# A change to a kernel

A Trainium2 kernel in Tile. Each change is traced through the code before it is run; then its result is given, and at the end why.

## The inputs

From the reference program:

~~~python
D_MODEL = 1024
BATCH = 1
SEQ = 512
DEPTH = 2
EPS = 1e-6
HG_HEADS = 4
HG_HEAD_DIM = 128
HG_DIM = HG_HEADS * HG_HEAD_DIM
GLA_HEADS = 4
GLA_DK = 64
GLA_DV = 128
GLA_KDIM = GLA_HEADS * GLA_DK
GLA_VDIM = GLA_HEADS * GLA_DV
GLA_RANK = 16
GLA_TAU = 16.0
LA_CHUNK = 64
NSA_HEADS = 8
NSA_KV_GROUPS = 2
NSA_REP = NSA_HEADS // NSA_KV_GROUPS
NSA_DH = 64
NSA_DIM = NSA_HEADS * NSA_DH
NSA_KV_DIM = NSA_KV_GROUPS * NSA_DH
CMP_STRIDE = 16
CMP_BLK = 2 * CMP_STRIDE
CMP_HID = 128
SLC_BLK = 64
N_SEL = 16
WIN = 512
Q_BLOCK = 128
ROPE_THETA = 500000.0
ROT_DIM = NSA_DH // 4
N_BRANCH = 3
FF_DIM = ((8 * D_MODEL // 3 + 255) // 256) * 256
IN_SPLITS = (HG_DIM, HG_DIM, HG_DIM, HG_DIM,
             GLA_KDIM, GLA_KDIM, GLA_VDIM, GLA_RANK, GLA_VDIM,
             NSA_DIM, NSA_KV_DIM, NSA_KV_DIM, NSA_KV_DIM, NSA_KV_DIM, NSA_KV_DIM, NSA_KV_DIM,
             3 * NSA_HEADS,
             N_BRANCH * D_MODEL)
IN_COLS = sum(IN_SPLITS)
_drawn_inputs = setup_inputs
def setup_inputs(seed: int = 0) -> dict:
    key = jax.random.key(seed)
    k = jax.random.split(key, 24)
    L, D = DEPTH, D_MODEL
    def nrm(kk, shape, scale):
        return jax.random.normal(kk, shape, jnp.float32) * scale
    def gain(kk, shape):
        return 1.0 + 0.02 * jax.random.normal(kk, shape, jnp.float32)
    return {
        'x': nrm(k[0], (BATCH, SEQ, D), 1.0),
        'norm1_g': gain(k[1], (L, D)),
        'w_in': nrm(k[2], (L, D, IN_COLS), D ** -0.5),
        'hg_lb': nrm(k[3], (L, HG_DIM), 0.5),
        'hg_norm_g': gain(k[4], (L, HG_DIM)),
        'gla_w2': nrm(k[5], (L, GLA_RANK, GLA_KDIM), GLA_RANK ** -0.5),
        'gla_b': nrm(k[6], (L, GLA_KDIM), 0.1),
        'gla_norm_g': gain(k[7], (L, GLA_VDIM)),
        'cmp_pos_k': nrm(k[8], (L, CMP_BLK, NSA_DH), 0.1),
        'cmp_pos_v': nrm(k[9], (L, CMP_BLK, NSA_DH), 0.1),
        'cmp_w1_k': nrm(k[10], (L, CMP_BLK * NSA_DH, CMP_HID), (CMP_BLK * NSA_DH) ** -0.5),
        'cmp_w2_k': nrm(k[11], (L, CMP_HID, NSA_DH), CMP_HID ** -0.5),
        'cmp_w1_v': nrm(k[12], (L, CMP_BLK * NSA_DH, CMP_HID), (CMP_BLK * NSA_DH) ** -0.5),
        'cmp_w2_v': nrm(k[13], (L, CMP_HID, NSA_DH), CMP_HID ** -0.5),
        'w_br_hg': nrm(k[14], (L, HG_DIM, D), HG_DIM ** -0.5),
        'w_br_gla': nrm(k[15], (L, GLA_VDIM, D), GLA_VDIM ** -0.5),
        'w_br_nsa': nrm(k[16], (L, NSA_DIM, D), NSA_DIM ** -0.5),
        'w_out': nrm(k[17], (L, D, D), D ** -0.5),
        'norm2_g': gain(k[18], (L, D)),
        'w_ffn_gate': nrm(k[19], (L, D, FF_DIM), D ** -0.5),
        'w_ffn_up': nrm(k[20], (L, D, FF_DIM), D ** -0.5),
        'w_ffn_down': nrm(k[21], (L, FF_DIM, D), FF_DIM ** -0.5),
        'final_norm_g': gain(k[22], (D,)),
    }
def setup_inputs(seed=0):
    import zlib
    import numpy as np
    out = dict(_drawn_inputs(seed))
    spreads = {}
    factors = {'hg_lb': 4.117,
     'hg_norm_g': 6.099,
     'gla_norm_g': 6.003,
     'cmp_pos_k': 45.945,
     'norm2_g': 2.836,
     'final_norm_g': 7.965,
     'cmp_pos_v': 5.005,
     'cmp_w1_k': 2.78,
     'cmp_w2_k': 2.839}
    for name, (base, spread) in spreads.items():
        noise = np.random.default_rng([zlib.crc32(name.encode()), seed]).standard_normal(out[name].shape)
        drawn = base * np.exp(spread * noise) if base else spread * noise
        out[name] = __import__('jax').numpy.asarray(drawn.astype(out[name].dtype))
    for name, factor in factors.items():
        out[name] = (out[name] * factor).astype(out[name].dtype)
    return out
~~~

## The kernel

This version passes the check below.

~~~python
from contextlib import ExitStack
import numpy as np
import concourse.bass as bass
import concourse.tile as tile
from concourse import mybir
F32 = mybir.dt.float32
F32R = mybir.dt.float32r
BF = mybir.dt.bfloat16
F16 = mybir.dt.float16
U8 = mybir.dt.uint8
AF = mybir.ActivationFunctionType
ALU = mybir.AluOpType
AX = mybir.AxisListType
MS = bass.MemoryType
P = 128
T = 512
NT = T // P
D = 1024
KD = D // P
DEPTH = 2
FF = 2816
NF = FF // P
EPS = 1e-6
LEVELS = (64, 32, 16, 8, 4, 2, 1)
NEG = -1e30
S14 = 2.0 ** 14
SPLITS = dict(hq=512, hf=512, hi=512, hog=512, gq=256, gk=256, gv=512, glr=16, gog=512,
              nq=512, nkc=128, nvc=128, nks=128, nvs=128, nkw=128, nvw=128, ngate=24, mgate=3072)
A_TILES = [("hq", 4), ("hf", 4), ("gk", 2), ("gq", 2), ("hog", 4), ("gog", 4), ("mgate", 24)]
N3 = 296
PIECES = {}
_at = 0
for _n, _c in A_TILES + [("hi", 4), ("gv", 4), ("n1", 4), ("n2", 4), ("wbr", 12), ("wout", 8),
                         ("gate", NF), ("up", NF), ("down", NF)]:
    PIECES[_n] = _at
    _at += _c
NPIECES = _at
SP = {}
_at = 0
for _n, _c in [("g1", 8), ("g2", 8), ("hgn", 4), ("glan", 4), ("glab", 2), ("posk", 16), ("posv", 16),
               ("l0", 4), ("l1", 4), ("w2k", 128), ("w2v", 64)]:
    SP[_n] = (_at, _c)
    _at += _c
NSP = _at
CF = {}
_at = 0
for _n, _c in [("ident", 128), ("causal", 128), ("cos", 32), ("sin", 32),
               ("cmpb", 128), ("cmp01", 128)]:
    CF[_n] = (_at, _c)
    _at += _c
NCF = _at
LAG1, LAG2 = 0, 0
PLAN = {"gla": (3, 1, 1, 1), "prep": (2,), "nsa": (2, 4, 6, 24)}
class Stream:
    def __init__(self, k, layer, first, per=8):
        self.k, self.layer, self.first, self.per = k, layer, first, per
        self.now, self.hl = -1, None
    def block(self, b):
        piece = b // self.per
        if piece != self.now:
            at = piece * self.per
            src = self.k.io["w"][self.layer, self.first + at // 8, :, at % 8 * P:at % 8 * P + self.per * P]
            self.now, self.hl = piece, self.k.weights(src, self.per * P)
        at = (b % self.per) * P
        return tuple(t[:, at:at + P] for t in self.hl)
class Kernel:
    def __init__(self, ctx, tc, io):
        self.tc, self.nc, self.io = tc, tc.nc, io
        self.cp = ctx.enter_context(tc.tile_pool(name="cp", bufs=1))
        self.sb = ctx.enter_context(tc.tile_pool(name="sb", bufs=1))
        self.pp = ctx.enter_context(tc.tile_pool(name="pp", bufs=1, space=MS.PSUM))
        self.dp = ctx.enter_context(tc.tile_pool(name="dp", bufs=1, space=MS.DRAM))
        self.uid = 0
        self.base = 0
        self.wcount = 0
        self.dense_last = None
        self.act_ins = []
        self.act_set = None
        self.act_name = None
        self.table("natural_log_exp_and_others")
    BUFS = dict(xt=1, xg=8, wraw=2, whi=2, wlo=2, y=16, nd=3, lq=8, ld=4, g=1, lr=2, w1=2, w2=2, w3=2,
                at=2, lv=2, v1=1, v2=1, v3=1, acc=1, rb=1, sc=1,
                mm=4, s=2, t=1, o=1)
    def name(self, tag):
        self.uid += 1
        return f"{tag}_{self.uid}"
    def st(self, tag, shape, dtype=F32):
        return self.sb.tile(shape, dtype, name=self.name(tag), tag=tag, bufs=self.BUFS.get(tag, 1))
    def pt(self, tag, shape, dtype=F32, label=""):
        return self.pp.tile(shape, dtype, name=self.name(tag + label), tag=tag, bufs=self.BUFS[tag])
    def hp(self, offset=6000):
        return self.tc.high_priority(offset=max(0, min(offset, self.tc.cur_priority - self.base)))
    def table(self, name):
        if name == self.act_name:
            return
        self.act_name = name
        ins = self.nc.scalar.preload_act_table_set(name)
        for i in self.act_ins:
            self.tc.add_manual_dep(ins.ins, i.name, mybir.DependencyInfo(
                mybir.DependencyClass.NoSync, mybir.DependencyReason.DATA), reason="table")
        self.act_ins = []
        self.act_set = ins.ins
    def act(self, out, in_, func, **kw):
        i = self.nc.scalar.activation(out, in_, func, **kw)
        if func not in (AF.Copy, AF.Identity, AF.Square):
            self.act_ins.append(i.ins)
            if self.act_set is not None:
                self.tc.add_manual_dep(i.ins, self.act_set.name, mybir.DependencyInfo(
                    mybir.DependencyClass.NoSync, mybir.DependencyReason.DATA), reason="table")
        return i
    def constants(self):
        nc, io = self.nc, self.io
        cf = self.cp.tile([P, NCF], F32, name="cf")
        nc.scalar.dma_start(cf, io["cf"])
        self.cf = {n: cf[:, a:a + c] for n, (a, c) in CF.items()}
        self.ident = self.cf["ident"]
        lm = self.cp.tile([P, 448], U8, name="lm")
        t = self.st("lq", [P, 448])
        nc.scalar.dma_start(t, io["lm"])
        nc.vector.tensor_copy(lm, t)
        self.lmask = lm.rearrange("p (l c) -> p l c", l=7)
        self.imask = self.cp.tile([P, P], U8, name="imask")
        nc.vector.tensor_copy(self.imask, self.ident)
        self.ident_b = self.cp.tile([P, P], BF, name="ident_b")
        nc.vector.tensor_copy(self.ident_b, self.ident)
        self.ident_h = self.cp.tile([P, P], F16, name="ident_h")
        nc.vector.tensor_copy(self.ident_h, self.ident)
        self.causal = self.cp.tile([P, P], BF, name="causal")
        nc.vector.tensor_copy(self.causal, self.cf["causal"])
        self.ones = self.cp.tile([P, P], F32, name="ones")
        nc.vector.memset(self.ones, 1.0)
        self.rmask = self.cp.tile([P, T], BF, name="rmask")
        nc.vector.memset(self.rmask, 1.0)
        nc.vector.memset(self.rmask.rearrange("p (c m) -> p c m", m=64)[:, :, 0:1], 0.0)
        self.eps = self.cp.tile([P, 1], F32, name="eps")
        nc.vector.memset(self.eps, EPS)
        self.one = self.ones[:, 0:1]
        self.tiny = self.cp.tile([P, 1], F32, name="tiny")
        nc.vector.memset(self.tiny, 1e-36)
        self.gf = self.cp.tile([P, 8], F32, name="gf")
        nc.scalar.dma_start(self.gf, io["gf"])
    def weights(self, src, n):
        nc = self.nc
        with self.hp():
            raw, hi, lo = (self.st(t, [P, n], d) for t, d in (("wraw", F32), ("whi", F32R), ("wlo", F32R)))
            nc.sync.dma_start(raw, src)
            nc.scalar.activation(hi, raw, AF.Copy)
            eng = nc.gpsimd if False else nc.vector
            self.wcount += 1
            eng.tensor_tensor(lo, raw, hi.bitcast(F32), op=ALU.subtract)
        return hi, lo
    def mm3(self, out, a, b, start, stop):
        mm = self.nc.tensor.matmul
        first = mm(out, a[0], b[0], start=start, stop=False)
        mm(out, a[0], b[1], start=False, stop=False)
        last = mm(out, a[1], b[0], start=False, stop=stop)
        if self.dense_last is not None:
            self.tc.add_manual_dep(first.ins, self.dense_last.name, mybir.DependencyInfo(
                mybir.DependencyClass.NoSync, mybir.DependencyReason.DATA), reason="dense order")
        self.dense_last = last.ins
    def split(self, hi, lo, x, scale=None):
        nc = self.nc
        nc.scalar.activation(hi, x, AF.Copy)
        nc.vector.tensor_tensor(lo, x, hi.bitcast(F32), op=ALU.subtract)
    def dense(self, stream, b0, rhs, label=""):
        return self.dense_many([(stream, b0)], rhs, label)[0]
    def dense_many(self, what, rhs, label=""):
        ps = [self.pt("mm", [P, T], label=label) for _ in what]
        n = len(rhs)
        for k in range(n):
            for p, (stream, b0) in zip(ps, what):
                self.mm3(p, stream.block(b0 + k), rhs[k], k == 0, k == n - 1)
        return ps
    def dense_t(self, pieces, xg, width, label=""):
        ps = [self.pt("mm", [P, T], label=label) for _ in range(NT)]
        k = 0
        for hi, lo in pieces:
            n = hi.shape[1] // width
            ki = [(c, i) for c in range(n) for i in range(NT)]
            if k + n == KD:
                ki = [(c, i) for i in range(NT) for c in range(n)]
            for c, i in ki:
                w = tuple(t[:, c * width:(c + 1) * width] for t in (hi, lo))
                x = tuple(t[:, i * P:(i + 1) * P] for t in xg[k + c])
                self.mm3(ps[i][:, :width], x, w, k + c == 0, k + c == KD - 1)
            k += n
        return ps
    def norm(self, x, g, tokens):
        nc = self.nc
        acc = self.st("og", [P, T])
        xg = []
        for k in range(KD):
            sq = acc if k == 0 else self.st("ld", [P, T])
            nc.scalar.activation(sq, x[:, k], AF.Square)
            if k:
                nc.vector.tensor_tensor(acc, acc, sq, op=ALU.add)
            t = self.st("xg", [P, 2, T], F32R)
            nc.scalar.activation(t[:, 0], x[:, k], AF.Copy, scale=g[:, k:k + 1])
            nc.vector.scalar_tensor_tensor(t[:, 1], x[:, k], g[:, k:k + 1], t[:, 0].bitcast(F32),
                                           op0=ALU.mult, op1=ALU.subtract)
            xg.append((t[:, 0], t[:, 1]))
        rb, rs = self.rstd(acc, tokens)
        return xg, rb, rs
    def rstd(self, acc, tokens):
        nc = self.nc
        with self.hp():
            ss = self.pt("t", [P, T])
            nc.tensor.matmul(ss, self.ones, acc, start=True, stop=True)
            rb = self.st("rb", [P, T])
            self.act(rb, ss, AF.Ln, scale=1.0 / D, bias=self.eps)
            self.act(rb, rb, AF.Exp, scale=-0.5)
            rs = None
            if tokens:
                ss = self.pt("t", [P, NT])
                for i in range(NT):
                    nc.tensor.matmul(ss[:, i:i + 1], acc[:, i * P:(i + 1) * P], self.one, start=True, stop=True)
                rs = self.st("rs", [P, NT])
                self.act(rs, ss, AF.Ln, scale=1.0 / D, bias=self.eps)
                self.act(rs, rs, AF.Exp, scale=-0.5)
        return rb, rs
    def logsig(self, out, x):
        nc = self.nc
        t = self.st("ld", [P, T])
        nc.vector.scalar_tensor_tensor(t, x, -1.0, x, op0=ALU.mult, op1=ALU.min)
        self.act(t, t, AF.Exp)
        self.act(t, t, AF.Ln, bias=self.one)
        nc.vector.scalar_tensor_tensor(out, x, 0.0, t, op0=ALU.min, op1=ALU.subtract)
    def hg_gates(self, l, h, K, B, x):
        nc = self.nc
        self.logsig(B, x)
        nc.vector.tensor_tensor(K, B, x, op=ALU.subtract)
        if l == 0:
            self.act(K, K, AF.Exp)
            return
        self.act(K, K, AF.Exp, bias=self.l1m[:, h:h + 1])
        nc.vector.tensor_scalar(B, B, self.ldiff[:, h:h + 1], None, op0=ALU.add)
        t = self.st("ld", [P, T])
        nc.vector.scalar_tensor_tensor(t, B, -1.0, B, op0=ALU.mult, op1=ALU.min)
        self.act(t, t, AF.Exp)
        self.act(t, t, AF.Ln, bias=self.one)
        nc.vector.scalar_tensor_tensor(B, B, 0.0, t, op0=ALU.max, op1=ALU.add)
        nc.vector.tensor_scalar(B, B, self.llb[:, h:h + 1], None, op0=ALU.add)
    def fit(self, xs, junk=None):
        nc = self.nc
        n = len(xs)
        acc = self.st("fa", [P, n])
        for i, x in enumerate(xs):
            nc.scalar.activation(self.st("w3", list(x.shape), BF) if junk is None else junk, x, AF.Square, accum_out=acc[:, i:i + 1])
        ps = self.pt("t", [P, n])
        nc.tensor.matmul(ps, self.ones, acc, start=True, stop=True)
        s = self.st("fs", [P, n])
        self.act(s, ps, AF.Ln, scale=S14 ** -2, bias=self.tiny)
        self.act(s, s, AF.Exp, scale=-0.5)
        inv = self.st("fi", [P, 1])
        if n == 2:
            nc.vector.tensor_tensor(inv, s[:, 0:1], s[:, 1:2], op=ALU.mult)
            nc.vector.reciprocal(inv, inv)
        else:
            nc.vector.reciprocal(inv, s)
        return s, inv
    def silu_to(self, out, x, s):
        nc = self.nc
        t = self.st("ld", [P, T])
        self.gate(t, x)
        nc.vector.scalar_tensor_tensor(out, x, s, t, op0=ALU.mult, op1=ALU.mult)
    def scan(self, B):
        self.nc.vector.tensor_tensor_scan(B, self.rmask, B, 0.0, op0=ALU.mult, op1=ALU.add)
    def attend(self, Q, K, B, heads, V, kc, done):
        nc, tc = self.nc, self.tc
        mm = nc.tensor.matmul
        ATs = []
        for _ in heads:
            at = self.st("at", [P, NT, T])
            nc.gpsimd.memset(at[:, :, 0:P], 0.0)
            ATs.append(at)
        prod = self.st("ld", [P, T])
        nc.vector.scalar_tensor_tensor(prod, Q, kc, K, op0=ALU.mult, op1=ALU.mult)
        for (p0, p1, _), at in zip(heads, ATs):
            ps = self.pt("s", [P, T])
            mm(ps, self.ones[p0:p1], prod[p0:p1], start=True, stop=True)
            nc.vector.copy_predicated(at[:, :, 0:P], self.imask[:, None].to_broadcast([P, NT, P]),
                                      ps.rearrange("p (j c) -> p j c", j=NT))
        pss = {}
        for li, L in enumerate(LEVELS):
            def halves(t):
                v = t.rearrange("p (g m) -> p g m", m=2 * L)
                return v[:, :, 0:L], v[:, :, L:]
            W = self.st("ld", [P, T])
            (wk, wq), (bk, bq) = halves(W), halves(B)
            ref = bk[:, :, L - 1:L].to_broadcast([P, T // (2 * L), L])
            nc.vector.tensor_tensor(wk, ref, bk, op=ALU.subtract)
            if L == 64:
                self.act(wk, wk, AF.Exp)
                self.act(wq, bq, AF.Exp)
            else:
                nc.vector.tensor_tensor(wq, bq, ref, op=ALU.subtract)
                self.act(W, W, AF.Exp)
            nc.vector.scalar_tensor_tensor(wk, wk, kc, halves(K)[0], op0=ALU.mult, op1=ALU.mult)
            nc.vector.tensor_tensor(wq, wq, halves(Q)[1], op=ALU.mult)
            w1, w2 = (self.st(f"w{n}", [P, T], F16) for n in (1, 2))
            nc.scalar.activation(w1, W, AF.Copy)
            nc.vector.tensor_tensor(w2, W, w1, op=ALU.subtract)
            for n, ((p0, p1, _), at) in enumerate(zip(heads, ATs)):
                if li % 2 == 0:
                    pss[n] = self.pt("s", [P, 2, NT, 64])
                ps = pss[n][:, li % 2]
                for j in range(NT):
                    a, b = [], []
                    for w in (w1, w2):
                        c = w[p0:p1, j * P:(j + 1) * P]
                        a.append(c)
                        b.append(c.rearrange("p (g m) -> p g m", m=2 * L)[:, :, L:])
                    for m, (x, y) in enumerate(((0, 1), (1, 0), (0, 0))):
                        mm(ps[:, j], a[x], b[y], start=m == 0, stop=m == 2)
                nc.vector.copy_predicated(
                    at[:, :, 0:P].rearrange("p j (g m) -> p j g m", m=2 * L)[:, :, :, L:],
                    self.lmask[:, li].rearrange("p (g m) -> p g m", m=L)[:, None].to_broadcast([P, NT, 64 // L, L]),
                    ps.rearrange("p j (g m) -> p j g m", m=L))
        v = B.rearrange("p (j c m) -> p j c m", c=2, m=64)
        s2 = self.st("s2", [P, NT])
        nc.vector.tensor_tensor(s2, v[:, :, 0, 63], v[:, :, 1, 63], op=ALU.add)
        e2 = self.st("e2", [P, NT])
        self.act(e2, s2, AF.Exp)
        Qt = self.st("ld", [P, T])
        q = Qt.rearrange("p (j c m) -> p j c m", c=2, m=64)
        nc.vector.tensor_tensor(q[:, 1:, 1], v[:, 1:, 1], v[:, 1:, 0, 63:64].to_broadcast([P, 3, 64]), op=ALU.add)
        nc.vector.tensor_copy(q[:, 1:, 0], v[:, 1:, 0])
        self.act(Qt[:, P:], Qt[:, P:], AF.Exp)
        nc.vector.tensor_tensor(Qt[:, 0:P], Qt[:, 3 * P:], Q[:, 3 * P:], op=ALU.mult)
        nc.vector.tensor_tensor(Qt[:, P:3 * P], Qt[:, P:3 * P], Q[:, P:3 * P], op=ALU.mult)
        nc.vector.tensor_scalar(Qt[:, 3 * P:], Qt[:, 0:P], e2[:, 2:3], None, op0=ALU.mult)
        Kt = self.st("lr", [P, T])
        k = Kt.rearrange("p (j c m) -> p j c m", c=2, m=64)
        nc.vector.tensor_tensor(k[:, 0:3, 1], v[:, 0:3, 1, 63:64].to_broadcast([P, 3, 64]), v[:, 0:3, 1], op=ALU.subtract)
        nc.vector.tensor_tensor(k[:, 0:3, 0], s2[:, 0:3, None].to_broadcast([P, 3, 64]), v[:, 0:3, 0], op=ALU.subtract)
        self.act(Kt[:, 0:3 * P], Kt[:, 0:3 * P], AF.Exp)
        nc.vector.tensor_tensor(Kt[:, 0:3 * P], Kt[:, 0:3 * P], K[:, 0:3 * P], op=ALU.mult)
        nc.vector.tensor_scalar(Kt[:, 3 * P:], Kt[:, 0:P], e2[:, 1:2], None, op0=ALU.mult)
        outs = []
        for (p0, p1, vc), at in zip(heads, ATs):
            def kt(n):
                return Kt[p0:p1, n * P:(n + 1) * P]
            ps = self.pt("s", [P, T])
            mm(ps[:, 0:P], kt(0), Qt[p0:p1, P:2 * P], start=True, stop=True)
            mm(ps[:, P:2 * P], kt(2), Qt[p0:p1, 0:P], start=True, stop=True)
            mm(ps[:, 2 * P:], kt(1), Qt[p0:p1, 2 * P:], start=True, stop=True)
            nc.scalar.activation(at[:, 0:3:2, P:2 * P], ps[:, 0:2 * P].rearrange("p (j c) -> p j c", j=2), AF.Copy, scale=kc)
            nc.scalar.activation(at[:, 1, P:3 * P], ps[:, 2 * P:], AF.Copy, scale=kc)
            ps = self.pt("s", [P, 2 * P])
            mm(ps, kt(3), Qt[p0:p1, 2 * P:], start=True, stop=True)
            nc.scalar.activation(at[:, 0, 2 * P:], ps, AF.Copy, scale=kc)
            o = self.pt("o", [P, T])
            for j in range(NT):
                mm(o[:, j * P:], V[:, j, vc * P:(vc + 1) * P], at[:, j, 0:T - j * P], start=j == 0, stop=j == NT - 1)
            outs.append(done(o, vc))
        return outs
    def finish(self, o, g, inv, kc, x, tag):
        nc = self.nc
        gi = self.st("gi", [P, 1])
        nc.vector.tensor_scalar(gi, inv, g, 1.0 / kc, op0=ALU.mult, op1=ALU.mult)
        sq = self.st("ld", [P, T])
        nc.scalar.activation(sq, o, AF.Square, scale=inv)
        ss = self.pt("t", [P, T])
        nc.tensor.matmul(ss, self.ones, sq, start=True, stop=True)
        t = self.st("ld", [P, T])
        nc.vector.tensor_scalar(t, x, -44.0, None, op0=ALU.max)
        self.act(t, t, AF.Exp, scale=-1.0)
        self.act(t, t, AF.Ln, bias=self.one)
        r = self.st("lr", [P, T])
        self.act(r, ss, AF.Ln, scale=kc ** -2 / P, bias=self.eps)
        nc.vector.scalar_tensor_tensor(t, r, 0.5, t, op0=ALU.mult, op1=ALU.add)
        self.act(t, t, AF.Exp, scale=-1.0)
        nc.vector.scalar_tensor_tensor(x, o, gi, x, op0=ALU.mult, op1=ALU.mult)
        nc.vector.tensor_tensor(x, x, t, op=ALU.mult)
        hi, lo = self.st(tag, [P, T], F32R), self.st(tag, [P, T], F32R)
        self.split(hi, lo, x)
        return hi, lo
    def evac(self, tag, ps, rb, scale=None):
        t = self.st(tag, [P, T])
        with self.hp():
            if scale is None:
                self.nc.vector.tensor_tensor(t, ps, rb, op=ALU.mult)
            else:
                self.nc.vector.scalar_tensor_tensor(t, ps, scale, rb, op0=ALU.mult, op1=ALU.mult)
        return t
    def evac_v(self, ps, rs):
        V = self.st("lv", [P, NT, T])
        with self.hp():
            for i in range(NT):
                self.nc.scalar.activation(V[:, i], ps[i], AF.Copy, scale=rs[:, i:i + 1])
        return V
    def rope(self, nd, i, n):
        nc = self.nc
        v = nd.rearrange("p h u d -> p (h u) d")[:, 0:2 * n]
        a, b = v[:, :, 0:8], v[:, :, 8:16]
        sh = [P, 2 * n, 8]
        c, s = (self.cf[k].rearrange("p (i d) -> p i d", i=NT)[:, i:i + 1].to_broadcast(sh) for k in ("cos", "sin"))
        tm = self.st("ld", [P, 4, 128])
        t = [tm[:, m, 0:16 * n].rearrange("p (h d) -> p h d", d=8) for m in range(4)]
        nc.vector.tensor_tensor(t[0], a, c, op=ALU.mult)
        nc.vector.tensor_tensor(t[1], b, s, op=ALU.mult)
        nc.vector.tensor_tensor(t[2], b, c, op=ALU.mult)
        nc.vector.tensor_tensor(t[3], a, s, op=ALU.mult)
        nc.vector.tensor_tensor(a, t[0], t[1], op=ALU.subtract)
        nc.vector.tensor_tensor(b, t[2], t[3], op=ALU.add)
    def spread(self, ps, rs, i):
        nd = self.st("nd", [P, 8, 2, 64])
        with self.hp():
            self.nc.scalar.activation(nd, ps.rearrange("p (h u d) -> p h u d", u=1, d=64).to_broadcast([P, 8, 2, 64]),
                                      AF.Copy, scale=rs[:, i:i + 1])
        return nd
    def layer(self, l, x, sp):
        nc, tc, io = self.nc, self.tc, self.io
        mm = nc.tensor.matmul
        sp = {n: sp[:, a:a + c] for n, (a, c) in SP.items()}
        self.table("natural_log_exp_and_others")
        if l:
            d = self.st("lbt", [P, 8])
            nc.vector.tensor_tensor(d[:, 0:4], sp["l1"], sp["l0"], op=ALU.subtract)
            nc.vector.tensor_tensor(d[:, 4:8], sp["l0"], sp["l1"], op=ALU.subtract)
            t = self.st("lbt2", [P, 8])
            nc.vector.scalar_tensor_tensor(t, d, -1.0, d, op0=ALU.mult, op1=ALU.min)
            self.act(t, t, AF.Exp)
            self.act(t, t, AF.Ln, bias=self.one)
            nc.vector.scalar_tensor_tensor(d, d, 0.0, t, op0=ALU.min, op1=ALU.subtract)
            self.llb, self.l1m = d[:, 0:4], d[:, 4:8]
            self.ldiff = self.st("ldiff", [P, 4])
            nc.vector.tensor_tensor(self.ldiff, self.l1m, self.llb, op=ALU.subtract)
        if l:
            xd = self.dp.tile([P, KD, T], F32, name=f"xd{l}")
            nc.gpsimd.dma_start(xd, x)
        else:
            xd = io["xT"]
        xg, rb, rs = self.norm(x, sp["g1"], True)
        def A(name, n, tag, scale=None):
            return self.evac(tag, self.dense(Stream(self, l, PIECES[name] + n), 0, xg, f"{name}{n}"), rb, scale)
        def Bg(name):
            s = [self.weights(io["w"][l, PIECES[name] + n], D) for n in range(4)]
            return self.dense_t(s, xg, T, name)
        yh, yg, m = [], [], []
        QS = Vg = small = None
        wbr = Stream(self, l, PIECES["wbr"], 4)
        def pair(h):
            if h == 0:
                p = self.dense_many([(Stream(self, l, PIECES[n]), 0) for n in ("hq", "hf")], xg, "hqf0")
                return [self.evac("lq", t, rb) for t in p]
            return [A(n, h, "lq") for n in ("hq", "hf")]
        def gpair(r):
            return A("gq", r, "lq", scale=0.125), A("gk", r, "lq")
        QKg = []
        QK = [pair(0)]
        Vh = self.evac_v(Bg("hi"), rs)
        QK.append(pair(1))
        for h in range(4):
            Q, K = QK[h]
            s, inv = self.fit([Q])
            self.silu_to(Q, Q, s)
            B = self.st("lq", [P, T])
            self.hg_gates(l, h, K, B, K)
            self.scan(B)
            def done(o, n):
                nonlocal QS, Vg, small
                if h == 0:
                    QS = self.nsa_q(Bg, rs)
                if h == 1:
                    Vg = self.evac_v(Bg("gv"), rs)
                    QK.append(pair(2))
                if h == 2:
                    small = self.small(l, xg, rs)
                    QK.append(pair(3))
                if h == 3:
                    QKg.append(gpair(0))
                return self.finish(o, sp["hgn"][:, n:n + 1], inv, S14, A("hog", n, "og"), "y")
            yh += self.attend(Q, K, B, [(0, P, h)], Vh, S14, done)
        v12, sg, glrT = small
        steps = [(br, d) for br in range(3) for d in range(KD)]
        g2 = []
        def fill(n):
            for _ in range(n):
                if not steps:
                    return
                br, d = steps.pop(0)
                if br == 2:
                    g2.append(self.mgate(A, br, d, "y"))
                else:
                    self.branch(A, br, (yh, yg)[br], m, d, wbr)
        for r in range(2):
            Q, K = QKg[r]
            s, inv = self.fit([Q, K])
            nc.vector.tensor_scalar(Q, Q, s[:, 0:1], None, op0=ALU.mult)
            nc.vector.tensor_scalar(K, K, s[:, 1:2], None, op0=ALU.mult)
            gw2 = self.st("w3", [16, 256])
            nc.sync.dma_start(gw2, io["gw2"][l])
            ps = self.pt("t", [P, T])
            mm(ps, gw2[:, r * P:(r + 1) * P], glrT, start=True, stop=True)
            z = self.st("ld", [P, T])
            nc.vector.tensor_scalar(z, ps, sp["glab"][:, r:r + 1], None, op0=ALU.add)
            B = self.st("lq", [P, T])
            self.logsig(B, z)
            nc.vector.tensor_scalar(B, B, 0.0625, None, op0=ALU.mult)
            self.scan(B)
            def done(o, n):
                fill(PLAN["gla"][n])
                if n == 0:
                    QKg.append(gpair(1))
                return self.finish(o, sp["glan"][:, n:n + 1], inv, 1.0, A("gog", n, "og"), "lq")
            yg += self.attend(Q, K, B, [(0, 64, 2 * r), (64, P, 2 * r + 1)], Vg, 1.0, done)
        yn = self.nsa(l, sp, Bg, rs, QS, *v12, sg, fill)
        for d in range(KD):
            self.branch(A, 2, yn, m, d, wbr, g2[d])
        m = self.split_m(m)
        x = self.st("xt", [P, KD, T])
        nc.gpsimd.dma_start(x, xd)
        s = Stream(self, l, PIECES["wout"])
        for n in range(KD):
            ps = self.dense(s, n * KD, m)
            with self.hp():
                nc.vector.tensor_tensor(x[:, n], x[:, n], ps, op=ALU.add)
        self.table("natural_log_exp_and_others")
        xg, rb, _ = self.norm(x, sp["g2"], False)
        self.table("silu_and_others")
        acts = self.act_slots()
        for f in range(NF):
            what = [(Stream(self, l, PIECES[n] + f), 0) for n in ("gate", "up")]
            pair = self.dense_many(what, xg, "f") if f == 0 else [self.dense(*w, xg, "f") for w in what]
            t1, t2 = (self.evac("ld", p, rb) for p in pair)
            self.act(t1, t1, AF.Silu)
            nc.vector.tensor_tensor(t1, t1, t2, op=ALU.mult)
            self.split(*acts[f], t1)
        s = Stream(self, l, PIECES["down"])
        for n in range(KD):
            ps = self.dense(s, n * NF, acts)
            with self.hp():
                nc.vector.tensor_tensor(x[:, n], x[:, n], ps, op=ALU.add)
        return x
    def act_slots(self):
        r = []
        for tag, n in (("y", 8), ("lq", 4)):
            for _ in range(n):
                r.append((self.st(tag, [P, T], F32R), self.st(tag, [P, T], F32R)))
        for tag in ("lv", "at"):
            for _ in range(2):
                t = self.st(tag, [P, 4, T], F32R)
                r += [(t[:, 0], t[:, 1]), (t[:, 2], t[:, 3])]
        for _ in range(2):
            t = self.st("nd", [P, 2, T], F32R)
            r.append((t[:, 0], t[:, 1]))
        return r
    def gate(self, x, src=None):
        nc = self.nc
        nc.vector.tensor_scalar(x, x if src is None else src, -44.0, None, op0=ALU.max)
        self.act(x, x, AF.Exp, scale=-1.0)
        self.act(x, x, AF.Ln, bias=self.one)
        self.act(x, x, AF.Exp, scale=-1.0)
    def branch(self, A, br, y, m, d, s, g=None):
        nc = self.nc
        ps = self.dense(s, (br * KD + d) * 4, y, f"br{br}d{d}")
        if g is None:
            g = self.mgate(A, br, d, "g" if br else "y")
        with self.hp():
            nc.vector.tensor_tensor(g, g, ps, op=ALU.mult)
        if br == 0:
            m.append(g)
        else:
            nc.vector.tensor_tensor(m[d], m[d], g, op=ALU.add)
    def mgate(self, A, br, d, tag):
        g = A("mgate", br * KD + d, tag)
        self.gate(g)
        return g
    def split_m(self, m):
        slots = []
        for _ in range(2):
            t = self.st("lv", [P, 4, T], F32R)
            slots += [(t[:, 0], t[:, 1]), (t[:, 2], t[:, 3])]
        for _ in range(4):
            slots.append((self.st("lq", [P, T], F32R), self.st("lq", [P, T], F32R)))
        for d in range(KD):
            self.split(*slots[d], m[d])
        return slots
    def small(self, l, xg, rs):
        nc, io = self.nc, self.io
        ps3 = self.dense_t([self.weights(io["w3"][l, :, a:b], b - a) for a, b in ((0, 888), (888, 1776), (1776, 2368))],
                           xg, N3, "n3")
        v1, v2 = (self.st(f"v{n}", [P, NT, 256], F16) for n in (1, 2))
        sg = self.st("sg", [P, NT, 24])
        glr = self.st("glr", [P, NT, 16])
        vf = self.st("nd", [P, NT, 256])
        with self.hp():
            for i in range(NT):
                sc = rs[:, i:i + 1]
                nc.scalar.activation(vf[:, i], ps3[i][:, 0:256], AF.Copy, scale=sc)
                nc.scalar.activation(sg[:, i], ps3[i][:, 256:280], AF.Copy, scale=sc)
                nc.scalar.activation(glr[:, i], ps3[i][:, 280:296], AF.Copy, scale=sc)
        s, inv = self.fit([vf], v2.bitcast(BF))
        nc.scalar.activation(v1, vf, AF.Copy, scale=s)
        nc.vector.scalar_tensor_tensor(v2, vf, s, v1, op0=ALU.mult, op1=ALU.subtract)
        nc.vector.tensor_scalar(sg, sg, -80.0, None, op0=ALU.max)
        self.act(sg, sg, AF.Exp, scale=-1.0)
        nc.vector.tensor_scalar(sg, sg, 1.0, None, op0=ALU.add)
        nc.vector.reciprocal(sg, sg)
        g12 = sg.rearrange("p i (h b) -> p i h b", b=3)[:, :, :, 1:3]
        nc.vector.tensor_scalar(g12, g12, inv, None, op0=ALU.mult)
        ps = self.pt("t", [16, T])
        for i in range(NT):
            nc.tensor.transpose(ps[:, i * P:(i + 1) * P], glr[:, i], self.ident)
        glrT = self.st("glrT", [16, T])
        nc.scalar.activation(glrT, ps, AF.Copy)
        return (v1, v2), sg, glrT
    def nsa_q(self, Bg, rs):
        nc, tp = self.nc, self.nc.tensor.transpose
        QS = self.st("xt", [P, 8, T], F32R)
        ps = Bg("n1")
        for i in range(NT):
            nd = self.spread(ps[i], rs, i)
            self.rope(nd, i, 8)
            c = slice(i * P, (i + 1) * P)
            for hh in range(2):
                pt = self.pt("t", [P, 4, P])
                for h in range(4):
                    tp(pt[:, h], nd[:, hh * 4 + h].rearrange("p u d -> p (u d)"), self.ident)
                q = QS[:, hh * 4:hh * 4 + 4, c]
                nc.scalar.activation(q, pt, AF.Copy, scale=0.125)
                nc.vector.scalar_tensor_tensor(q[64:], pt[64:], 0.125, q[64:].bitcast(F32),
                                               op0=ALU.mult, op1=ALU.subtract)
        return QS
    def nsa(self, l, sp, Bg, rs, QS, v1, v2, sg, fill):
        nc, io = self.nc, self.io
        mm, tp = nc.tensor.matmul, nc.tensor.transpose
        KH, KL = (self.st("lv", [P, 2, NT, 2, P], F32R) for _ in range(2))
        KAB = [self.st("nd", [P, 2 * 512 + 8]) for _ in range(2)]
        for t in KAB:
            nc.gpsimd.memset(t[:, 1024:], 0.0)
        ps = Bg("n2")
        for i in range(NT):
            nd = self.spread(ps[i], rs, i)
            self.rope(nd, i, 6)
            pt = self.pt("t", [P, 4, P])
            for n in range(4):
                tp(pt[:, n], nd[:, 2 + n].rearrange("p u d -> p (u d)"), self.ident)
            kv = pt.rearrange("p (b g) c -> p b g c", b=2)
            kh, kl = (t[:, :, i].rearrange("p g b c -> p b g c") for t in (KH, KL))
            nc.scalar.activation(kh, kv, AF.Copy)
            nc.vector.tensor_tensor(kl, kv, kh.bitcast(F32), op=ALU.subtract)
            pt = self.pt("t", [P, 4, P])
            for n, h in enumerate((0, 1, 6, 7)):
                tp(pt[:, n], nd[:, h].rearrange("p u d -> p (u d)"), self.ident)
            for n, pos in enumerate(("posk", "posv")):
                for par in range(2):
                    rows = slice(par * 64, par * 64 + 64)
                    src = pt[rows, 2 * n:2 * n + 2].rearrange("p g (m c u) -> p g m c u", c=8, u=2)[:, :, :, :, par]
                    for ab in range(2):
                        dst = KAB[n][rows, ab * 512:(ab + 1) * 512].rearrange("p (g m c) -> p g m c", g=2, c=8)
                        nc.vector.tensor_tensor(
                            dst[:, :, i * 8:(i + 1) * 8], src,
                            sp[pos][rows, ab * 8:(ab + 1) * 8][:, None, None].to_broadcast([64, 2, 8, 8]), op=ALU.add)
        fill(PLAN["prep"][0])
        hidT = []
        for n in range(2):
            pt = self.pt("t", [64, P])
            for pc in range(16):
                if pc % 4 == 0:
                    w1 = self.st("lr", [P, T])
                    nc.sync.dma_start(w1, io["cw1"][l, n, :, pc * P:pc * P + T])
                ab, q = pc // 8, pc % 8
                a = ab * 520 + q
                mm(pt, KAB[n][:, a:a + 505:8], w1[:, pc % 4 * P:(pc % 4 + 1) * P], start=pc == 0, stop=pc == 15)
            xx = self.st("hx", [64, P])
            nc.vector.tensor_copy(xx, pt)
            z = self.st("hz", [64, P])
            nc.vector.tensor_tensor(z, xx, xx, op=ALU.mult)
            nc.vector.tensor_scalar(z, z, 0.044715, 1.0, op0=ALU.mult, op1=ALU.add)
            nc.vector.tensor_tensor(z, z, xx, op=ALU.mult)
            nc.vector.tensor_scalar(z, z, -50.0, None, op0=ALU.max)
            self.act(z, z, AF.Exp, scale=-2.0 * float(np.sqrt(2.0 / np.pi)))
            nc.vector.tensor_scalar(z, z, 1.0, None, op0=ALU.add)
            nc.vector.reciprocal(z, z)
            nc.vector.tensor_tensor(z, z, xx, op=ALU.mult)
            pt = self.pt("t", [P, 2, 32])
            tp(pt.rearrange("p g n -> p (g n)"), z, self.ident[0:64, 0:64])
            h = self.st(f"hidT{n}", [P, 2, 3 * n + 1, 32])
            nc.gpsimd.memset(h, 0.0)
            nc.vector.tensor_copy(h[:, :, :, 0:31], pt[:, :, None, 0:31].to_broadcast([P, 2, 3 * n + 1, 31]))
            hidT.append(h)
        SC = self.st("nd", [P, NT, 8, 32])
        vbd = []
        for g in range(2):
            pt = self.pt("t", [P, 32])
            mm(pt, sp["w2k"], hidT[0][:, g, 0], start=True, stop=True)
            kp = []
            for n in range(2):
                t = self.st("lr", [P, 640], F32R)
                nc.gpsimd.memset(t[:, 0:512].bitcast(F32), 0.0)
                kp.append(t)
            dg = [t.rearrange("p (r c) -> p r c", c=160)[:, :, 0:32] for t in kp]
            src = pt[:, None].to_broadcast([P, 4, 32])
            nc.scalar.activation(dg[0], src, AF.Copy)
            nc.vector.tensor_tensor(dg[1], src, dg[0].bitcast(F32), op=ALU.subtract)
            ps = self.pt("s", [P, T])
            for r in range(4):
                for n in range(2):
                    mm(ps, kp[n][:, r * P:(r + 1) * P], QS[:, g * 4 + r], start=r + n == 0, stop=r + n == 4)
            sct = self.st("ld", [P, T])
            nc.scalar.activation(sct, ps, AF.Copy)
            pt = self.pt("t", [P, NT, 4, 32])
            for i in range(NT):
                tp(pt[:, i].rearrange("p r n -> p (r n)"), sct[:, i * P:(i + 1) * P], self.ident)
            nc.vector.tensor_tensor(
                SC[:, :, g * 4:(g + 1) * 4], pt,
                self.cf["cmpb"].rearrange("p (i u n) -> p i u n", i=NT, u=1).to_broadcast([P, NT, 4, 32]), op=ALU.add)
            pt = self.pt("t", [P, 64])
            mm(pt, hidT[1][:, g].rearrange("p r n -> p (r n)"), sp["w2v"], start=True, stop=True)
            vb = self.st("w3", [P, 4, 64])
            nc.gpsimd.memset(vb, 0.0)
            for r in range(4):
                nc.scalar.activation(vb[32 * r:32 * r + 32, r], pt[32 * r:32 * r + 32], AF.Copy)
            vbd.append(vb)
        mc = self.st("mc", [P, NT * 8])
        s3 = SC.rearrange("p i h n -> p (i h) n")
        nc.vector.tensor_reduce(mc, s3, axis=AX.X, op=ALU.max)
        nc.vector.tensor_tensor(s3, s3, mc[:, :, None].to_broadcast([P, 32, 32]), op=ALU.subtract)
        self.act(s3, s3, AF.Exp)
        nc.vector.tensor_tensor(SC, SC, self.cf["cmp01"].rearrange("p (i u n) -> p i u n", i=NT, u=1).to_broadcast([P, NT, 8, 32]),
                                op=ALU.mult)
        fc = self.st("fc", [P, NT, 8])
        f2 = fc.rearrange("p i h -> p (i h)")
        nc.vector.tensor_reduce(f2, s3, axis=AX.X, op=ALU.add)
        nc.vector.tensor_scalar(f2, f2, 0.5, None, op0=ALU.max)
        nc.vector.reciprocal(f2, f2)
        gates = sg.rearrange("p i (h b) -> p i h b", b=3)
        nc.vector.tensor_tensor(fc, fc, gates[:, :, :, 0], op=ALU.mult)
        yh, yl = (self.st("at", [P, 4, T], F32R) for _ in range(2))
        Ys = {}
        def start(i):
            ac = self.st("ld", [P, 2, P])
            pt = self.pt("t", [P, 2, P])
            for g in range(2):
                tp(pt[:, g], SC[:, i, g * 4:(g + 1) * 4].rearrange("p r n -> p (r n)"), self.ident)
            nc.scalar.activation(ac, pt, AF.Copy)
            po = self.pt("o", [P, 8, 64])
            for g in range(2):
                mm(po[:, g * 4:(g + 1) * 4].rearrange("p h d -> p (h d)"), ac[:, g],
                   vbd[g].rearrange("p r d -> p (r d)"), start=True, stop=True)
            Y = Ys[i] = self.st("og", [P, 8, 64])
            nc.vector.tensor_tensor(Y, po, fc[:, i, :, None].to_broadcast([P, 8, 64]), op=ALU.mult)
        def scores(u):
            i, h, brs = u["i"], u["h"], u["brs"]
            if u["new"]:
                start(i)
            g, n, nb = h // 4, len(brs), (i + 1) * P
            q = QS[:, h, i * P:(i + 1) * P]
            ps = self.pt("s", [P, i + 1, n, P])
            b0 = brs[0]
            for t, kk in enumerate((KH, KL)):
                mm(ps, q, kk[:, g, 0:i + 1, b0:b0 + n], start=t == 0, stop=False)
            for b in range(n):
                mm(ps[:, i, b], self.ident_b, self.causal, start=False, stop=b == n - 1)
            pv = ps.rearrange("p j b c -> p b j c")
            nm, sums = self.st("nm", [P, n]), self.st("sums", [P, n])
            nc.vector.tensor_reduce(nm, pv, axis=AX.XY, op=ALU.max, negate=True)
            a = self.st("ld", [P, n, nb])
            for b in range(n):
                self.act(a[:, b].rearrange("p (j c) -> p j c", c=P), pv[:, b], AF.Exp,
                         bias=nm[:, b:b + 1], accum_out=sums[:, b:b + 1])
            af = a.rearrange("p b c -> p (b c)")
            ah, al = (self.st(t, [P, n * nb], F16) for t in ("w1", "w2"))
            nc.vector.tensor_copy(ah, af)
            nc.vector.tensor_tensor(al, af, ah, op=ALU.subtract)
            u.update(ah=ah, al=al, sums=sums, w=n * nb, nb=nb)
        def turn(u):
            w = u["w"]
            pt = self.pt("t", [P, 2, w], F16)
            for t, src in enumerate((u["ah"], u["al"])):
                for j in range(w // P):
                    tp(pt[:, t, j * P:(j + 1) * P], src[:, j * P:(j + 1) * P], self.ident_h)
            aT = u["aT"] = self.st("lr", [P, 2, w], F16)
            nc.scalar.activation(aT, pt, AF.Copy)
        def values(u):
            i, h, brs, aT, nb, sums = (u[k] for k in ("i", "h", "brs", "aT", "nb", "sums"))
            g, b0, n = h // 4, brs[0], len(brs)
            po = self.pt("o", [P, n, 64])
            for b in range(n):
                br = b0 + b
                seq = [(j, t, v) for j in range(i + 1) for t, v in ((0, v1), (0, v2), (1, v1))]
                for m, (j, t, v) in enumerate(seq):
                    mm(po[:, b], aT[:, t, b * nb + j * P:b * nb + (j + 1) * P],
                       v[:, j, br * 128 + g * 64:br * 128 + g * 64 + 64], start=m == 0, stop=m == len(seq) - 1)
            f = self.st("f", [P, n])
            nc.vector.reciprocal(f, sums)
            nc.vector.tensor_tensor(f, f, gates[:, i, h, 1 + b0:1 + b0 + n], op=ALU.mult)
            Y = Ys[i]
            for b in range(n):
                nc.vector.scalar_tensor_tensor(Y[:, h], po[:, b], f[:, b:b + 1], Y[:, h], op0=ALU.mult, op1=ALU.add)
            if u["last"]:
                stop(i)
        def stop(i):
            fill(PLAN["nsa"][i])
            pt = self.pt("t", [P, 4, P])
            for c in range(4):
                tp(pt[:, c], Ys[i][:, 2 * c:2 * c + 2].rearrange("p h d -> p (h d)"), self.ident)
            c = slice(i * P, (i + 1) * P)
            nc.scalar.activation(yh[:, :, c], pt, AF.Copy)
            nc.vector.tensor_tensor(yl[:, :, c], pt, yh[:, :, c].bitcast(F32), op=ALU.subtract)
        units = []
        for i in range(NT):
            us = [dict(i=i, h=h, brs=brs, new=False, last=False)
                  for h in range(8) for brs in (((0, 1),) if i < 2 else ((0,), (1,)))]
            us[0]["new"] = us[-1]["last"] = True
            units += us
        n = len(units)
        for u in range(n + LAG2):
            if u < n:
                scores(units[u])
            if 0 <= u - LAG1 < n:
                turn(units[u - LAG1])
            if 0 <= u - LAG2 < n:
                values(units[u - LAG2])
        return [(yh[:, c], yl[:, c]) for c in range(4)]
    def final(self, x):
        nc = self.nc
        self.table("natural_log_exp_and_others")
        acc = self.st("og", [P, T])
        for k in range(KD):
            sq = acc if k == 0 else self.st("ld", [P, T])
            nc.scalar.activation(sq, x[:, k], AF.Square)
            if k:
                nc.vector.tensor_tensor(acc, acc, sq, op=ALU.add)
        rb, _ = self.rstd(acc, False)
        for k in range(KD):
            o = self.st("lq", [P, T])
            nc.vector.scalar_tensor_tensor(o, x[:, k], self.gf[:, k:k + 1], rb, op0=ALU.mult, op1=ALU.mult)
            nc.sync.dma_start(self.io["out"][:, k], o)
def build(tc, io):
    with ExitStack() as ctx:
        k = Kernel(ctx, tc, io)
        nc = tc.nc
        x = k.st("xt", [P, KD, T])
        for l in range(DEPTH):
            sp = k.st("sp", [P, NSP])
            nc.scalar.dma_start(sp, io["sp"][l])
            if l == 0:
                for n in range(KD):
                    nc.sync.dma_start(x[:, n], io["xT"][:, n])
                    if n == 0:
                        k.base = tc.cur_priority
                k.constants()
            x = k.layer(l, x, sp)
        k.final(x)
def constants():
    cf = np.zeros((P, NCF), np.float32)
    lm = np.zeros((P, 7 * 64), np.float32)
    def put(n, v):
        a, c = CF[n]
        cf[:, a:a + c] = np.asarray(v, np.float32).reshape(P, c)
    r = np.arange(P)
    put("ident", np.eye(P))
    put("causal", np.where(r[None, :] > r[:, None], NEG, 0.0))
    inv = np.float32(500000.0) ** (-np.arange(0, 16, 2, dtype=np.float32) / np.float32(16))
    ang = (np.arange(T, dtype=np.float32)[:, None] * inv[None, :].astype(np.float32)).astype(np.float32)
    put("cos", np.cos(ang).reshape(NT, P, 8).transpose(1, 0, 2))
    put("sin", np.sin(ang).reshape(NT, P, 8).transpose(1, 0, 2))
    t = np.arange(T).reshape(NT, P).T[:, :, None]
    n = np.arange(32)[None, None]
    ok = (16 * n + 31 <= t) & (n < 31)
    put("cmpb", np.where(ok, 0.0, NEG))
    put("cmp01", ok)
    for li, L in enumerate(LEVELS):
        q = np.array([g * 2 * L + L + m for g in range(64 // L) for m in range(L)])
        lm[:, li * 64:(li + 1) * 64] = (r[:, None] // (2 * L) == q[None] // (2 * L)) & (r[:, None] % (2 * L) < L)
    return cf, lm
def pack(inp):
    f = {n: np.ascontiguousarray(np.asarray(v)) for n, v in inp.items()}
    off, at = {}, 0
    for n, c in SPLITS.items():
        off[n] = (at, at + c)
        at += c
    def col(l, n):
        return f["w_in"][l][:, off[n][0]:off[n][1]]
    def tiles(w):
        k, n = w.shape
        return w.reshape(k // P, P, n // P, P).transpose(2, 0, 1, 3)
    def pieces(blocks):
        b = blocks.reshape(-1, 8, P, P)
        return b.transpose(0, 2, 1, 3).reshape(-1, P, D)
    def cols(w):
        return w.reshape(4, 2, P, T).transpose(0, 2, 1, 3).reshape(4, P, D)
    ws, w3s, sps = [], [], []
    for l in range(DEPTH):
        kv = {n: col(l, n) for n in ("nkc", "nks", "nkw", "nvc", "nvs", "nvw")}
        parts = [pieces(tiles(col(l, n))) for n, _ in A_TILES]
        parts += [cols(col(l, "hi")), cols(col(l, "gv")), cols(col(l, "nq")),
                  cols(np.concatenate([kv["nkc"], kv["nks"], kv["nkw"], kv["nvc"]], 1))]
        br = np.stack([tiles(f[n][l]) for n in ("w_br_hg", "w_br_gla", "w_br_nsa")])
        parts.append(pieces(br))
        parts += [pieces(tiles(f[n][l])) for n in ("w_out", "w_ffn_gate", "w_ffn_up", "w_ffn_down")]
        ws.append(np.concatenate(parts, 0))
        c3 = np.concatenate([kv["nvs"], kv["nvw"], col(l, "ngate"), col(l, "glr")], 1)
        w3s.append(c3.reshape(KD, P, N3).transpose(1, 0, 2).reshape(P, KD * N3))
        def vec(v):
            return v.reshape(-1, P).T
        def pos(v):
            return v.reshape(16, P).T
        w2k = f["cmp_w2_k"][l]
        sps.append(np.concatenate([vec(f["norm1_g"][l]), vec(f["norm2_g"][l]), vec(f["hg_norm_g"][l]),
                                   vec(f["gla_norm_g"][l]), vec(f["gla_b"][l]), pos(f["cmp_pos_k"][l]),
                                   pos(f["cmp_pos_v"][l]), vec(f["hg_lb"][0]), vec(f["hg_lb"][1]),
                                   w2k, w2k, f["cmp_w2_v"][l]], 1))
    cf, lm = constants()
    c = np.ascontiguousarray
    cw1 = np.stack([f["cmp_w1_k"], f["cmp_w1_v"]], 1).reshape(DEPTH, 2, 16, P, P).transpose(0, 1, 3, 2, 4)
    return {
        "xT": c(f["x"][0].T.reshape(KD, P, T).transpose(1, 0, 2)),
        "w": c(np.stack(ws)), "w3": c(np.stack(w3s)), "sp": c(np.stack(sps)), "gw2": f["gla_w2"],
        "cw1": c(cw1.reshape(DEPTH, 2, P, 16 * P)), "gf": c(f["final_norm_g"].reshape(KD, P).T),
        "cf": cf, "lm": lm,
    }
def kernel(**inputs):
    import concourse.bacc as _bacc
    from concourse.bass_utils import run_bass_kernel_spmd as _run
    arrays = pack(inputs)
    nc = _bacc.Bacc("TRN2", target_bir_lowering=False, num_devices=1)
    io = {n: nc.dram_tensor(n, a.shape, mybir.dt.from_np(a.dtype), kind="ExternalInput").ap()
          for n, a in arrays.items()}
    io["out"] = nc.dram_tensor("out", (P, KD, T), F32, kind="ExternalOutput").ap()
    with tile.TileContext(nc) as tc:
        build(tc, io)
    r = _run(nc, [arrays], core_ids=[0])
    o = np.asarray(r.results[0]["out"])
    return np.ascontiguousarray(o.transpose(2, 1, 0).reshape(1, T, D))
~~~

## The check

Each version is built for the chip and then run in the instruction-level simulator with its race detector on. The run must end, and the outputs must be finite and agree with the reference within bounds. A version can fail by a data race, a semaphore race, a deadlock, NaN or inf, wrong values, a read of memory that it has not written, or a refusal by the build. The simulator fills memory that was never written with NaN and refuses most reads of bytes that still belong to an earlier tile. Tile gives a tile its slot at its first write; tiles of one tag take their slots in the order in which the code first writes them, while other ready work may be reordered; a deadlock over slots is found when the kernel is built.

## Change 1, to the kernel above

~~~diff
--- before.py
+++ after.py
@@ -49,7 +49,7 @@
     CF[_n] = (_at, _c)
     _at += _c
 NCF = _at
-LAG1, LAG2 = 0, 0
+LAG1, LAG2 = 1, 2
 PLAN = {"gla": (3, 1, 1, 1), "prep": (2,), "nsa": (2, 4, 6, 24)}
 class Stream:
     def __init__(self, k, layer, first, per=8):
@@ -78,7 +78,7 @@
         self.act_set = None
         self.act_name = None
         self.table("natural_log_exp_and_others")
-    BUFS = dict(xt=1, xg=8, wraw=2, whi=2, wlo=2, y=16, nd=3, lq=8, ld=4, g=1, lr=2, w1=2, w2=2, w3=2,
+    BUFS = dict(xt=1, xg=8, wraw=2, whi=2, wlo=2, y=16, nd=3, lq=8, ld=4, g=1, nm=2, sums=4, f=2, lr=2, w1=2, w2=2, w3=2,
                 at=2, lv=2, v1=1, v2=1, v3=1, acc=1, rb=1, sc=1,
                 mm=4, s=2, t=1, o=1)
     def name(self, tag):
~~~

### Trace

1. The hunks.
   - `LAG1, LAG2 = 1, 2`: the unit loop in `nsa` runs scores(u), turn(u-1), values(u-2). Apart from `fill`, it takes tiles of tags nm, sums, ld, w1, w2, lr, f, "og" (through `Ys`), and PSUM tags s, t, o.
   - `BUFS`: adds nm=2, sums=4, f=2; nothing is removed. Before, these three took `.get(tag, 1)` = 1.

2. Loop bounds. `for u in range(n + LAG2)`. For i<2 there are 8 units each, for i=2,3 16 each, so n=48 and u runs 0..49. u=0: scores(0). u=1: scores(1), turn(0). u=2: scores(2), turn(1), values(0). u=48: turn(47), values(46). u=49: values(47). Every unit gets all three stages in order, so `u["ah"]` and `u["aT"]` exist when read.

3. Slots of w1/w2 (2 each). scores(u) writes ah and al of unit u; turn(u-1) reads those of u-1 afterwards. When scores(u) first writes its w1, the slot holder is unit u-2, whose last reader turn(u-2) was issued in iteration u-1. Two live tiles suffice.

4. Slots of lr (2). turn(u-1) writes aT(u-1); values(u-2) then reads aT(u-2). At the write of aT(u-1), the slot holder is aT(u-3), read by values(u-3) in iteration u-1, earlier in code. Does anything else take "lr" between? `fill` inside stop(i) calls `branch`/`mgate`, with tags g, y, ld, mm and weights; `finish` is not called there. No lr. Closed.

5. Slots of sums. sums(u) is read in values(u), issued at iteration u+2. At scores(u), live are u-2 and u-1 plus u: three, and 4 slots exist. nm is read within scores: 2 is ample. f is used within values: 2 is ample. Shapes [P,n] vary 2 to 1; slots are sized to the maximum.

6. Tag "og", with `BUFS.get("og",1)` = 1. `Y = Ys[i] = self.st("og", [P, 8, 64])` is first written in `start(i)`, called by scores of the first unit of block i. Its last readers are in `stop(i)`: `tp(pt[:, c], Ys[i][:, 2 * c:2 * c + 2]...)`.
   - Block 0 is units 0..7, and unit 8 has `new`. Iteration 8: scores(8) calls start(1), which writes Y(1) into og. Then turn(7), values(6). Iteration 9: scores(9), turn(8), values(7), which updates Y(0) and calls stop(0).
   - So Y(1) is first written in code before the last accesses of Y(0). Only one slot exists: Y(1)'s first write must wait for the release of Y(0), which depends on values(6), values(7) and the stop(0) transposes.

7. Can the scheduler move those past the write? "Other ready work may be reordered", so values(6) and values(7) could run while Y(1)'s write waits, if nothing they need stands behind it. The chain is traced.
   - start(1) on code order: `ac` ("ld"), `pt` ("t"), `po` ("o"), then Y. PSUM tags t=1 and o=1. po of start(1) takes the sole "o" slot, and its only reader is the `tensor_tensor(Y, po, ...)` that writes Y(1).
   - values(6) needs `po = self.pt("o", [P, n, 64])`. Tiles of one tag are first written in code order, so values(6)'s po comes after start(1)'s po and needs its release. That release needs the write of Y(1).
   - The write of Y(1) needs the release of Y(0), which needs values(6) and values(7) to finish. This is a cycle: Y(1) write → Y(0) release → values(6) → slot "o" → start(1)'s po release → Y(1) write.

8. Does the o slot admit an escape? `mm=4, s=2, t=1, o=1` fills 8 banks, with o one. `pt` passes `bufs=self.BUFS[tag]`, so exactly one. An alternative order, with values(6)'s po before start(1)'s, would break the code order of first writes in the tag. No escape. Even with free "o", fill in stop(0) would not touch og: `mgate` uses "g"/"y".

9. With LAG 0,0 the order was scores(7), turn(7), values(7)+stop(0), then start(1); og then needs one slot. The cycle comes solely from the lag.

10. Remaining places. PSUM t is written in turn and consumed by the ScalarE copy at once; s has two slots and scores consumes its own. start also uses t, consumed by `ac`. "ld" has 4: `ac` and `a` die within scores. SBUF growth is a few dozen bytes per partition: no space issue. Final-unit indices are unchanged. `yh`/`yl` on tag "at" are allocated once, unaffected.

11. Weighing. The lag itself is well supplied in w1, lr and sums, but the block accumulator has one slot while two blocks overlap by two units. The wait cycle at the block 0/1 boundary exists on every schedule that keeps tag order, and slot allocation meets it before any simulated instruction. The forecast is a deadlock found while building.

Verdict before the run: it deadlocks (chance of passing: 4 in 100).

### Result

The version deadlocked.

~~~text
DeadlockException: Deadlock detected!
Tile sp_1729_9518 (needed by I-9519, InstDMACopy from kernel.py::839) is waiting for a slot of tag 'sp' of pool 'sb' (bufs=1); all of that tag's slots are held by sp_2_68.
Tile xt_1354_6961 (needed by I-6962, InstDMACopy from kernel.py::513) is waiting for a slot of tag 'xt' of pool 'sb' (bufs=1); all of that tag's slots are held by xt_104_652.
Tile o_790_4366 (needed by I-4367, InstMatmult from kernel.py::785) is waiting for a slot of tag 'o' of pool 'pp' (bufs=1); all of that tag's slots are held by o_780_4339.
Tile og_781_4342 (needed by I-4343, InstTensorTensor from kernel.py::744) is waiting for a slot of tag 'og' of pool 'sb' (bufs=1); all of that tag's slots are held by og_703_4091.
Tile f_830_4578 (needed by I-4579, InstReciprocal from kernel.py::788) is waiting for a slot of tag 'f' of pool 'sb' (bufs=2); all of that tag's slots are held by f_791_4373, f_801_4411.
Tile t_820_4532 (needed by I-4533, InstMatmult from kernel.py::799) is waiting for a slot of tag 't' of pool 'pp' (bufs=1); all of that tag's slots are held by t_798_4393.
Tile lr_799_4402 (needed by I-4403, InstActivation from kernel.py::776) is waiting for a slot of tag 'lr' of pool 'sb' (bufs=2); all of that tag's slots are held by lr_775_4320, lr_789_4364.
Tile sums_843_4633 (needed by I-4636, InstActivation from kernel.py::104) is waiting for a slot of tag 'sums' of pool 'sb' (bufs=4); all of that tag's slots are held by sums_784_4350, sums_794_4384, sums_823_4545, sums_833_4589.
Tile s_861_4715 (needed by I-4716, InstMatmult from kernel.py::754) is waiting for a slot of tag 's' of pool 'pp' (bufs=2); all of that tag's slots are held by s_841_4627, s_851_4671.
Tile w1_835_4594 (needed by I-4596, InstTensorCopy from kernel.py::766) is waiting for a slot of tag 'w1' of pool 'sb' (bufs=2); all of that tag's slots are held by w1_796_4389, w1_825_4550.
[cut]
~~~

## Trying a fix

Step 7 found it: o_790 waits on o_780, whose reader writes og_781, which waits on og_703, the previous block's Y. Calling start(i) from values, after the previous block's stop, supplies the missing order without a second "og" slot; the lags stay.

~~~diff
--- before.py
+++ after.py
@@ -745,6 +745,4 @@
         def scores(u):
             i, h, brs = u["i"], u["h"], u["brs"]
-            if u["new"]:
-                start(i)
             g, n, nb = h // 4, len(brs), (i + 1) * P
             q = QS[:, h, i * P:(i + 1) * P]
@@ -777,4 +775,6 @@
         def values(u):
             i, h, brs, aT, nb, sums = (u[k] for k in ("i", "h", "brs", "aT", "nb", "sums"))
+            if u["new"]:
+                start(i)
             g, b0, n = h // 4, brs[0], len(brs)
             po = self.pt("o", [P, n, 64])
~~~

values(7) and stop(0) now precede start(1), so each Y is released in code before the next is written. Live tiles stay within their slots: w1 and w2 two, lr two, sums three of four, t and o one. The extra small buffers are a few dozen bytes each, and the patch adds no space. A count missed elsewhere, or the space total of both pools, is the remaining risk, and it is small. Chance of passing: 94 in 100.

The patched version passed the check.

The run confirms that the build now ends and that the values hold in the simulator with LAG1, LAG2 = 1, 2; the patched version was not run on a chip. The patch cures the fault for the check. It gives up only issuing a new block's `start` early, beside its first scores. A second "og" slot is another likely place to mend.

## Why change 1 failed

The rule that decides the case is slot order: the tiles of one tag are first written in the order in which the code writes them, and a tile waits until a slot of its tag is free. It comes from the check's statement.

With both lags at 0, `stop(0)` preceded `start(1)` in the code. Each "og" and "o" slot was therefore asked for only after the last use of its holder.

On a chip. The build stops while the instructions are being ordered, so no program exists and nothing reaches a chip.

The trace in hindsight. The forecast was right, and steps 6 and 7 decide the case. The recount holds: 8+8+16+16 = 48 units, u from 0 to 49, three live sums in four slots, and two live tiles each for w1 and lr.

One detail is false: step 4 lists "ld" among the tags that `fill` takes, but `branch` and `mgate` gate their tile in place and take only "g" or "y", "mm" and the weight tags. Step 10's few dozen bytes fit the unpadded data; the five added slots take 160 bytes per partition once each is padded to 32. Neither bears on the verdict.

The waits on lr, sums and w1 in the message do not contradict steps 3 to 5, because those waits last only because values(6) cannot proceed. The patched version passed with the same counts and both lags kept, which bears that out.

To carry over. When a software lag is added to a unit loop that opens and closes a per-block accumulator, count the accumulators live at the block boundary against that tag's slots. Check too whether the new block's opening can hold every slot of another tag that the old block's closing still needs. Where the opening is first needed by a late stage, it can be moved into that stage.
